# A change to a kernel

A Trainium2 kernel in Tile for eight cores. Each change is traced through the code before it is run; then its result is given, and at the end why.

## The inputs

From the reference program:

~~~python
D_MODEL = 2048
BATCH = 1
SEQ = 256
DEPTH = 1
PLE_DIM = 256
CONV_WIDTH = D_MODEL // 2
CONV_K = 3
HG_DK = 128
HG_DV = 128
HG_HEADS = (D_MODEL // 2) // HG_DV
CHUNK = 32
D_FF = ((8 * D_MODEL // 3 + 127) // 128) * 128
LN_EPS = 1e-5
RMS_EPS = 1e-6
ALPHA = (2.0 * DEPTH) ** 0.25
BETA = (8.0 * DEPTH) ** -0.25
MIX_SIZES = (CONV_WIDTH,) * 3 + (HG_HEADS * HG_DK,) * 2 + (HG_HEADS * HG_DV,) * 2 + (D_MODEL,) * 2
MIX_COLS = sum(MIX_SIZES)
kernel_name = "hybrid_conv_hgrn2_macaron_deepnorm"
_drawn_inputs = setup_float32
def setup_float32(seed: int = 0) -> dict:
    key = jax.random.key(0)
    ks = jax.random.split(key, 18)
    nrm = lambda k, shape, scale: jax.random.normal(k, shape, jnp.float32) * scale
    L = DEPTH
    return {
        "x": nrm(ks[0], (BATCH, SEQ, D_MODEL), 1.0),
        "p": nrm(ks[1], (L, BATCH, SEQ, PLE_DIM), 1.0),
        "ln_g": 1.0 + nrm(ks[2], (L, 4, D_MODEL), 0.02),
        "ln_b": nrm(ks[3], (L, 4, D_MODEL), 0.02),
        "ffn1_w_in": nrm(ks[4], (L, D_MODEL, 2 * D_FF), D_MODEL ** -0.5),
        "ffn1_w_out": nrm(ks[5], (L, D_FF, D_MODEL), BETA * D_FF ** -0.5),
        "mix_w_in": nrm(ks[6], (L, D_MODEL, MIX_COLS), D_MODEL ** -0.5),
        "conv_w": nrm(ks[7], (L, CONV_K, CONV_WIDTH), CONV_K ** -0.5),
        "hg_lower_bound": nrm(ks[8], (L + 1, HG_HEADS * HG_DK), 0.1),
        "hg_norm_w": 1.0 + nrm(ks[9], (L, HG_DV), 0.02),
        "branch_w_conv": nrm(ks[10], (L, CONV_WIDTH, D_MODEL), BETA * CONV_WIDTH ** -0.5),
        "branch_w_hgrn": nrm(ks[11], (L, HG_HEADS * HG_DV, D_MODEL), BETA * (HG_HEADS * HG_DV) ** -0.5),
        "mix_w_out": nrm(ks[12], (L, D_MODEL, D_MODEL), BETA * D_MODEL ** -0.5),
        "ffn2_w_in": nrm(ks[13], (L, D_MODEL, 2 * D_FF), D_MODEL ** -0.5),
        "ffn2_w_out": nrm(ks[14], (L, D_FF, D_MODEL), BETA * D_FF ** -0.5),
        "ple_w_gate": nrm(ks[15], (L, D_MODEL, D_MODEL), D_MODEL ** -0.5),
        "ple_w_proj": nrm(ks[16], (L, PLE_DIM, D_MODEL), BETA * PLE_DIM ** -0.5),
    }
def setup_float32(seed=0):
    import zlib
    import numpy as np
    out = dict(_drawn_inputs(seed))
    spreads = {}
    factors = {'hg_lower_bound': 8.0, 'hg_norm_w': 8.0}
    for name, (base, spread) in spreads.items():
        noise = np.random.default_rng([zlib.crc32(name.encode()), seed]).standard_normal(out[name].shape)
        drawn = base * np.exp(spread * noise) if base else spread * noise
        out[name] = __import__('jax').numpy.asarray(drawn.astype(out[name].dtype))
    for name, factor in factors.items():
        out[name] = (out[name] * factor).astype(out[name].dtype)
    return out
def setup_inputs():
    return {k: jnp.asarray(v).astype(jnp.bfloat16) for k, v in setup_float32(0).items()}
~~~

## The kernel

This version passes the check below.

~~~python
import numpy as np
import ml_dtypes
from concourse import mybir
import concourse.bass as bass
from concourse.kernels.custom_comms import mesh
S8 = ("core_a", "core_b", "hbm")
RG = [list(range(8))]
BF = mybir.dt.bfloat16
I32 = mybir.dt.int32
F32 = mybir.dt.float32
ACT = mybir.ActivationFunctionType
ALU = mybir.AluOpType
ALPHA = 2.0 ** 0.25
LN_EPS = 1e-5
RMS_EPS = 1e-6
FF = 688
KT = [128, 128, 128, 128, 128, 48]
def input_shard_spec():
    return {
        "ffn1_w_out": (None, S8, None),
        "ffn2_w_out": (None, S8, None),
        "conv_w": (None, None, S8),
        "hg_lower_bound": (None, S8),
        "branch_w_conv": (None, None, S8),
        "branch_w_hgrn": (None, None, S8),
        "mix_w_out": (None, S8, None),
        "ple_w_gate": (None, None, S8),
        "ple_w_proj": (None, None, S8),
    }
def _masks():
    s = np.arange(128)[:, None]
    t = np.arange(128)[None, :]
    out = np.zeros((128, 8, 128), np.float32)
    for l in range(7):
        m = 64 >> l
        out[:, l] = (s // (2 * m) == t // (2 * m)) & ((s // m) % 2 == 0) & ((t // m) % 2 == 1)
    out[:, 7] = s == t
    return out
def kernel(tc, ins, outs):
    nc = tc.nc
    PE, V, A, G, SP = nc.tensor, nc.vector, nc.scalar, nc.gpsimd, nc.sync
    pid = nc.sync.partition_id()
    sync_dep = mybir.DependencyInfo(mybir.DependencyClass.Sync, mybir.DependencyReason.DATA)
    order_dep = mybir.DependencyInfo(mybir.DependencyClass.NoSync, mybir.DependencyReason.DATA)
    masks_np = _masks().reshape(128, 1024).astype(ml_dtypes.bfloat16)
    ident_np = np.eye(128, dtype=np.float32).astype(ml_dtypes.bfloat16)
    masks_d = nc.inline_tensor(masks_np, name="gla_masks")
    ident_d = nc.inline_tensor(ident_np, name="ident_tbl")
    with tc.sbuf_pool(name="wts", bufs=1) as wp, tc.sbuf_pool(name="acts", bufs=1) as ap, \
            tc.sbuf_pool(name="work", bufs=2) as wk, tc.psum_pool(name="ps", bufs=8) as pp:
        def bank(dt=F32):
            return pp.tile([128, 512 if dt == F32 else 1024], dt, name="bank", tag="bank")
        chain = {}
        def mm_(bk, dst, lhsT, rhs, start, stop):
            i = PE.matmul(dst, lhsT, rhs, start=start, stop=stop)
            prev = chain.get(id(bk))
            if prev is not None:
                tc.add_manual_dep(i.ins, prev[1].ins.name, order_dep, reason="bank order")
            chain[id(bk)] = (bk, i)
        x_d = ins["x"][0]
        xraw, xload = [], []
        for h in range(2):
            xr = ap.tile([128, 2048], BF, name=f"xraw{h}", tag=f"xraw{h}")
            xload.append(SP.dma_start(out=xr[:], in_=x_d[h * 128:(h + 1) * 128, :]))
            xraw.append(xr)
        ident = ap.tile([128, 128], BF, name="ident")
        A.dma_start(out=ident[:], in_=ident_d[:, :])
        warm = bank()
        for _ in range(40):
            PE.matmul(warm[:, 0:128], ident[:], ident[:], start=True, stop=True)
        xor_ = wk.tile([32, 2048], BF, name="xor", tag="send")
        SP.dma_start(out=xor_[:], in_=x_d.rearrange("(h n) d -> h n d", h=2)[:, bass.ds(pid * 16, 16), :])
        masks = ap.tile([128, 8, 128], BF, name="masks")
        A.dma_start(out=masks[:].rearrange("p a b -> p (a b)"), in_=masks_d[:, :])
        issued = []
        def wload(out, in_):
            i = SP.dma_start(out=out, in_=in_)
            if len(issued) >= 4:
                tc.add_manual_dep(i.ins, issued[-4].ins.name, sync_dep, reason="load window")
            issued.append(i)
        def load_ffn(n, otags):
            w_in = ins[f"ffn{n}_w_in"][0]
            w_out = ins[f"ffn{n}_w_out"][0]
            win, wout = [], []
            for k in range(16):
                t = wp.tile([128, 1408], BF, name=f"win{n}_{k}", tag=f"win{k}")
                G.memset(t[:, 1392:1408], 0.0)
                wload(t[:, 0:704], w_in[k * 128:(k + 1) * 128, bass.ds(pid * FF, 704)])
                wload(t[:, 704:1392], w_in[k * 128:(k + 1) * 128, 5504:11008][:, bass.ds(pid * FF, FF)])
                win.append(t)
            for k in range(6):
                t = wp.tile([128, 2048], BF, name=f"wout{n}_{k}", tag=otags[k])
                if k == 5:
                    G.memset(t[:, :], 0.0)
                wload(t[:KT[k]], w_out[k * 128:k * 128 + KT[k], :])
                wout.append(t)
            return win, wout
        def load_mix():
            w = ins["mix_w_in"][0]
            res = {}
            secs = w[:, 0:7168].rearrange("p (s n) -> p s n", s=7)
            gat = w[:, 7168:11264].rearrange("p (s n) -> p s n", s=2)
            for nm, lo, hi in (("hg", 3, 7), ("cv", 0, 3), ("gt", 0, 2)):
                ts = []
                for k in range(16):
                    if k % 4 == 0:
                        c = 128 * (hi - lo) if nm != "gt" else 512
                        t = wp.tile([128, 4, c], BF, name=f"mix_{nm}{k // 4}", tag=f"mix_{nm}{k // 4}")
                    if nm == "gt":
                        src, d = gat[k * 128:(k + 1) * 128, :, bass.ds(pid * 256, 256)], 2
                    else:
                        src, d = secs[k * 128:(k + 1) * 128, lo:hi, bass.ds(pid * 128, 128)], hi - lo
                    wload(t[:, k % 4, :].rearrange("p (a b) -> p a b", a=d), src)
                    ts.append(t[:, k % 4, :])
                res[nm] = ts
            return res
        def load_rows(key, nk, cols, tag):
            per = 2048 // cols
            ts = []
            for i in range((nk + per - 1) // per):
                n = min(per, nk)
                t = wp.tile([128, n, cols], BF, name=f"w_{key}{i}", tag=tag[i])
                wload(t[:], ins[key][0, i * per * 128:(i * per + n) * 128, :].rearrange("(k p) n -> p k n", p=128))
                ts += [t[:, k, :] for k in range(n)]
            return ts
        ffn1 = load_ffn(1, [f"wout{k}" for k in range(6)])
        lng = ap.tile([128, 4, 16], F32, name="lng")
        lnb = ap.tile([128, 4, 16], F32, name="lnb")
        for key, dst in (("ln_g", lng), ("ln_b", lnb)):
            raw = ap.tile([64, 128], BF, name=f"raw_{key}")
            A.dma_start(out=raw[:], in_=ins[key][0].rearrange("l (j p) -> (l j) p", p=128))
            b = bank(BF)
            PE.transpose(b[:, 0:64], raw[:], ident[:64, :64])
            V.tensor_copy(dst[:].rearrange("p a b -> p (a b)"), b[:, 0:64])
        craw = ap.tile([6, 128], BF, name="craw")
        A.dma_start(out=craw[0:3, :], in_=ins["conv_w"][0])
        A.dma_start(out=craw[3:5, :], in_=ins["hg_lower_bound"][:, :])
        A.dma_start(out=craw[5:6, :], in_=ins["hg_norm_w"][:, :])
        cst = ap.tile([128, 8], F32, name="cst")
        b = bank(BF)
        PE.transpose(b[:, 0:6], craw[:], ident[:6, :6])
        V.tensor_copy(cst[:, 0:6], b[:, 0:6])
        normw = cst[:, 5:6]
        lbt = ap.tile([128, 4], F32, name="lbt")
        V.tensor_sub(lbt[:, 0:1], cst[:, 3:4], cst[:, 4:5])
        A.activation(lbt[:, 1:2], lbt[:, 0:1], ACT.Tanh, scale=0.5)
        V.tensor_scalar(lbt[:, 2:3], lbt[:, 1:2], 0.25, 0.75, op0=ALU.mult, op1=ALU.add)
        V.tensor_scalar(lbt[:, 3:4], lbt[:, 1:2], -0.25, 0.25, op0=ALU.mult, op1=ALU.add)
        fA, fB = lbt[:, 2:3], lbt[:, 3:4]
        epsr = ap.tile([128, 1], F32, name="epsr")
        V.memset(epsr[:], RMS_EPS)
        onesd = ap.tile([128, 128], F32, name="onesd")
        V.memset(onesd[:], 1.0 / 2048.0)
        onesr = ap.tile([128, 128], BF, name="onesr")
        V.memset(onesr[:], 1.0 / 128.0)
        xT = []
        for h in range(2):
            t = ap.tile([128, 16, 128], BF, name=f"xT{h}", tag=f"yall{h}")
            for q in range(2):
                b = bank(BF)
                for j in range(8):
                    PE.transpose(b[:, j * 128:(j + 1) * 128], xraw[h][:, (q * 8 + j) * 128:(q * 8 + j + 1) * 128], ident[:])
                dst = t[:, q * 8:(q + 1) * 8, :].rearrange("p a b -> p (a b)")
                (V.tensor_copy if q == 0 else A.copy)(dst, b[:])
            xT.append(t)
        ax = []
        b = bank(BF)
        for j in range(16):
            PE.transpose(b[:, j * 32:(j + 1) * 32], xor_[:, j * 128:(j + 1) * 128], ident[:32, :32])
        for h in range(2):
            t = ap.tile([128, 16, 16], F32, name=f"ax0_{h}")
            V.tensor_scalar(t[:], b[:, 0:512].rearrange("p (j h t) -> p j h t", j=16, h=2)[:, :, h, :], ALPHA, None, op0=ALU.mult)
            ax.append(t)
        mixw = load_mix()
        bwc = load_rows("branch_w_conv", 8, 256, ["wout0"])
        bwh = load_rows("branch_w_hgrn", 8, 256, ["wout1"])
        wmo = load_rows("mix_w_out", 2, 2048, ["wout2", "wout3"])
        ffn2 = load_ffn(2, ["mix_hg0", "mix_hg1", "mix_hg2", "mix_hg3", "mix_gt0", "mix_gt1"])
        wg = load_rows("ple_w_gate", 16, 256, ["mix_gt2", "mix_gt3"])
        wpj = load_rows("ple_w_proj", 2, 256, ["mix_cv0"])
        def evac(i, dst, src, scale=None):
            if i % 2 == 0:
                if scale is None:
                    V.tensor_copy(dst, src)
                else:
                    V.tensor_scalar(dst, src, scale, None, op0=ALU.mult)
            else:
                if scale is None:
                    A.copy(dst, src)
                else:
                    A.mul(dst, src, scale)
        def ffn_in(h, rhs, w):
            win, _ = w
            banks = [bank() for _ in range(3)]
            for k in range(16):
                for m in range(11):
                    g = m // 4
                    mm_(banks[g], banks[g][:, (m % 4) * 128:(m % 4 + 1) * 128], win[k][:, m * 128:(m + 1) * 128], rhs(k),
                        k == 0 and m % 4 == 0, k == 15 and m in (3, 7, 10))
            hT = ap.tile([128, 6, 128], BF, name="hT", tag=f"hT{h}")
            sa = wk.tile([128, 6, 128], F32, name="sa", tag="D")
            G.memset(hT[64:128, 5, :], 0.0)
            v3 = lambda t: t.rearrange("p (a b) -> p a b", b=128)
            A.activation(sa[:, 0:4, :].rearrange("p a b -> p (a b)"), banks[0][:], ACT.Silu)
            A.activation(sa[:, 4, :], banks[1][:, 0:128], ACT.Silu)
            A.activation(sa[0:64, 5, :], banks[1][0:64, 128:256], ACT.Silu)
            V.tensor_mul(hT[0:64, 0:3, :], sa[0:64, 0:3, :], v3(banks[1][64:128, 128:512]))
            V.tensor_mul(hT[64:128, 0:2, :], sa[64:128, 0:2, :], v3(banks[1][0:64, 256:512]))
            V.tensor_mul(hT[0:64, 3:6, :], sa[0:64, 3:6, :], v3(banks[2][64:128, 0:384]))
            V.tensor_mul(hT[64:128, 2:5, :], sa[64:128, 2:5, :], v3(banks[2][0:64, 0:384]))
            return hT
        def down(h, lhs, rhs, nk, scale=None):
            send = wk.tile([128, 8, 16, 16], BF, name="send", tag="send")
            for q in range(4):
                b = bank()
                for j in range(4):
                    for k in range(nk):
                        mm_(b, b[:, j * 128:(j + 1) * 128], lhs(k, q * 4 + j), rhs(k), k == 0, k == nk - 1)
                evac(q, send[:, :, q * 4:(q + 1) * 4, :].rearrange("p s j t -> p j s t"),
                     b[:].rearrange("p (j s t) -> p j s t", j=4, s=8), scale)
            return send
        def a2a(h, send, f):
            recv = wk.tile([128, 8, f], BF, name="recv", tag="D" if f == 256 else "recv32")
            mesh.tile_mesh_alltoall_device(tc, recv[:], send, replica_groups=RG, stream=f"s{h}")
            return recv
        def allgather(h, mine, f, tag):
            t = ap.tile([128, 8, f], BF, name="xall", tag=f"{tag}{h}")
            mesh.tile_mesh_allgather_device(tc, t[:], mine, "R p f -> S p R f", replica_groups=RG, stream=f"s{h}")
            return t
        def layernorm(h, y, li, last=False):
            A.activation(y[:, 1, :], y[:, 0, :], ACT.Square)
            st = wk.tile([128, 2, 16], F32, name="st")
            V.tensor_reduce(st[:], y[:].rearrange("p a (j t) -> p a t j", j=16), op=ALU.add, axis=mybir.AxisListType.X)
            b = bank()
            PE.matmul(b[:, 0:32], onesd[:], st[:].rearrange("p a t -> p (a t)"), start=True, stop=True)
            s2 = wk.tile([128, 4, 16], F32, name="s2")
            V.tensor_copy(s2[:, 0:2, :].rearrange("p a t -> p (a t)"), b[:, 0:32])
            V.tensor_mul(s2[:, 2, :], s2[:, 0, :], s2[:, 0, :])
            V.tensor_sub(s2[:, 3, :], s2[:, 1, :], s2[:, 2, :])
            V.tensor_scalar(s2[:, 1, :], s2[:, 3, :], LN_EPS, None, op0=ALU.add)
            v_, r_, t_ = s2[:, 1, :], s2[:, 3, :], s2[:, 2, :]
            V.tensor_scalar(t_.bitcast(I32), v_.bitcast(I32), 1, None, op0=ALU.logical_shift_right)
            V.tensor_scalar(r_.bitcast(I32), t_.bitcast(I32), -1.0, float(0x5F3759DF), op0=ALU.mult, op1=ALU.add)
            for _ in range(3):
                V.scalar_tensor_tensor(t_, r_, -0.5, r_, op0=ALU.mult, op1=ALU.mult)
                V.tensor_mul(t_, t_, v_)
                V.scalar_tensor_tensor(r_, t_, 1.5, r_, op0=ALU.add, op1=ALU.mult)
            y3 = y[:, 0, :].rearrange("p (j t) -> p j t", j=16)
            bc = lambda v: v.unsqueeze(1).to_broadcast([128, 16, 16])
            bj = lambda v: v.unsqueeze(2).to_broadcast([128, 16, 16])
            yn = wk.tile([128, 16, 16], F32, name="yn")
            V.tensor_sub(yn[:], y3, bc(s2[:, 0, :]))
            V.tensor_mul(yn[:], yn[:], bc(s2[:, 3, :]))
            V.tensor_mul(yn[:], yn[:], bj(lng[:, li, :]))
            yb = wk.tile([128, 16, 16], BF, name="yb")
            V.tensor_tensor(yb[:], yn[:], bj(lnb[:, li, :]), op=ALU.add)
            if last:
                return yb, None
            a = ap.tile([128, 16, 16], F32, name=f"ax{li}_{h}", tag=f"axn{h}{li % 2}")
            G.tensor_add(a[:], yn[:], bj(lnb[:, li, :]))
            G.tensor_scalar(a[:], a[:], ALPHA, None, op0=ALU.mult)
            return yb, a
        def reduce_ln(h, recv, scale, axh, li):
            r2 = wk.tile([128, 1024], BF, name="r2", tag="E")
            rv = recv[:].rearrange("p r f -> p (r f)")
            V.tensor_add(r2[:], rv[:, 0:1024], rv[:, 1024:2048])
            r1 = wk.tile([128, 512], F32, name="r1", tag="Kd")
            V.tensor_add(r1[:], r2[:, 0:512], r2[:, 512:1024])
            r0 = wk.tile([128, 256], F32, name="r0")
            V.tensor_add(r0[:], r1[:, 0:256], r1[:, 256:512])
            y = wk.tile([128, 2, 256], F32, name="y", tag="Qd")
            V.scalar_tensor_tensor(y[:, 0, :], r0[:], scale, axh[:].rearrange("p j t -> p (j t)"), op0=ALU.mult, op1=ALU.add)
            return layernorm(h, y, li)
        def xrhs(t):
            return lambda j: t[:, :, j * 16:(j + 1) * 16]
        def ffn(li, w, xs, axs):
            hs, sends = [], []
            for h in range(2):
                hT = ffn_in(h, xs[h], w)
                sends.append(down(h, lambda k, j: w[1][k][:, j * 128:(j + 1) * 128],
                                  lambda k, hT=hT: hT[:, k, :], 6))
            return finish(sends, 0.5, axs, li)
        def finish(sends, scale, axs, li):
            xs, axn = [], []
            for h in range(2):
                recv = a2a(h, sends[h][:].rearrange("p s j t -> p s (j t)"), 256)
                yb, a = reduce_ln(h, recv, scale, axs[h], li)
                xs.append(xrhs(allgather(h, yb[:].rearrange("p j t -> p (j t)"), 256, "xall")))
                axn.append(a)
            return xs, axn
        xs, axs = ffn(0, ffn1, [lambda j: xT[0][:, j, :], lambda j: xT[1][:, j, :]], ax)
        praw = ap.tile([128, 2, 256], BF, name="praw")
        A.dma_start(out=praw[:], in_=ins["p"][0, 0].rearrange("(h t) c -> t h c", h=2))
        pT = ap.tile([128, 2, 2, 128], BF, name="pT")
        b = bank(BF)
        for h in range(2):
            for c in range(2):
                PE.transpose(b[:, (h * 2 + c) * 128:(h * 2 + c + 1) * 128], praw[:, h, c * 128:(c + 1) * 128], ident[:])
        V.tensor_copy(pT[:].rearrange("p a b c -> p (a b c)"), b[:, 0:512])
        state = {}
        def mix(h, x):
            b0, b1, b2 = bank(), bank(), bank()
            for nm, bk, n in (("hg", b0, 4), ("cv", b1, 3), ("gt", b2, 4)):
                for k in range(16):
                    wt = mixw[nm][k]
                    for m in range(n):
                        mm_(bk, bk[:, m * 128:(m + 1) * 128], wt[:, m * 128:(m + 1) * 128], x(k), k == 0 and m == 0, k == 15 and m == n - 1)
            ysend = wk.tile([128, 2, 128], BF, name="ysend")
            vT = wk.tile([128, 128], BF, name="vT")
            A.copy(vT[:], b0[:, 256:384])
            th = wk.tile([128, 128], F32, name="th")
            A.activation(th[:], b0[:, 128:256], ACT.Tanh, scale=0.5)
            q = wk.tile([128, 128], BF, name="q")
            A.activation(q[:], b0[:, 0:128], ACT.Silu)
            sg = wk.tile([128, 128], F32, name="sg")
            A.activation(sg[:], b0[:, 384:512], ACT.Silu)
            lf = wk.tile([128, 128], F32, name="lf")
            A.activation(lf[:], th[:], ACT.Ln, scale=fB, bias=fA)
            k_ = wk.tile([128, 128], BF, name="k_")
            fBn = lbn
            V.tensor_scalar(k_[:], th[:], fBn, fB, op0=ALU.mult, op1=ALU.add)
            cum = wk.tile([128, 128], F32, name="cum")
            V.tensor_tensor_scan(cum[:], lf[:], lf[:], 0.0, op0=ALU.add, op1=ALU.bypass)
            D = wk.tile([128, 8, 128], F32, name="D")
            for l in range(7):
                m = 64 >> l
                cv = cum[:].rearrange("p (n w) -> p n w", w=2 * m)
                ref = cv[:, :, m - 1:m].to_broadcast([128, 64 // m, 2 * m])
                eng = G if l in (1, 3, 5) else V
                eng.tensor_tensor(D[:, l, :].rearrange("p (n w) -> p n w", w=2 * m), cv, ref, op=ALU.subtract)
            if h == 0:
                G.tensor_tensor(D[:, 7, :], cum[:], cum[:, 127:128].to_broadcast([128, 128]), op=ALU.subtract)
            else:
                G.tensor_copy(D[:, 7, :], cum[:])
            Df = D[:].rearrange("p a b -> p (a b)")
            V.scalar_tensor_tensor(Df, Df, -1.0, Df, op0=ALU.mult, op1=ALU.min)
            E = wk.tile([128, 8, 128], BF, name="E")
            A.activation(E[:].rearrange("p a b -> p (a b)"), Df, ACT.Exp)
            Kd = wk.tile([128, 8, 128], BF, name="Kd")
            Qd = wk.tile([128, 8, 128], BF, name="Qd")
            V.tensor_mul(Kd[:], E[:], k_[:].unsqueeze(1).to_broadcast([128, 8, 128]))
            V.tensor_mul(Qd[:], E[:], q[:].unsqueeze(1).to_broadcast([128, 8, 128]))
            tb = bank(BF)
            PE.transpose(tb[:, 0:128], vT[:], ident[:])
            v = ap.tile([128, 128], BF, name=f"v{h}")
            A.copy(v[:], tb[:, 0:128])
            s0, s1 = bank(), bank()
            for l in range(7):
                sb = s0 if l < 4 else s1
                mm_(sb, sb[:, (l % 4) * 128:(l % 4 + 1) * 128], Kd[:, l, :], Qd[:, l, :], True, True)
            mm_(s1, s1[:, 384:512], k_[:], q[:], True, True)
            SM = wk.tile([128, 8, 128], BF, name="SM")
            V.tensor_mul(SM[:, 0:4, :].rearrange("p a b -> p (a b)"), s0[:], masks[:, 0:4, :].rearrange("p a b -> p (a b)"))
            V.tensor_mul(SM[:, 4:8, :].rearrange("p a b -> p (a b)"), s1[:], masks[:, 4:8, :].rearrange("p a b -> p (a b)"))
            ob = bank()
            if h == 0:
                kx = ap.tile([128, 128], BF, name="kx")
                G.tensor_copy(kx[:], Kd[:, 7, :])
                state["kx"], state["v"] = kx, v
            else:
                mm_(ob, ob[:, 128:256], state["kx"][:], Qd[:, 7, :], True, True)
                SX = wk.tile([128, 128], BF, name="SX")
                A.copy(SX[:], ob[:, 128:256])
            for l in range(8):
                mm_(ob, ob[:, 0:128], v[:], SM[:, l, :], l == 0, l == 7 and h == 0)
            if h == 1:
                mm_(ob, ob[:, 0:128], state["v"][:], SX[:], False, True)
            o2 = wk.tile([128, 128], BF, name="o2")
            A.activation(o2[:], ob[:, 0:128], ACT.Square)
            mm_(ob, ob[:, 256:384], onesr[:], o2[:], True, True)
            rs = wk.tile([128, 128], F32, name="rs")
            A.activation(rs[:], ob[:, 256:384], ACT.Ln, bias=epsr[:])
            A.activation(rs[:], rs[:], ACT.Exp, scale=-0.5)
            on = wk.tile([128, 128], F32, name="on", tag="cum")
            V.scalar_tensor_tensor(on[:], ob[:, 0:128], normw, sg[:], op0=ALU.mult, op1=ALU.mult)
            V.tensor_mul(ysend[:, 1, :], on[:], rs[:])
            cc = wk.tile([128, 128], F32, name="cc", tag="lf")
            A.copy(cc[:], b1[:, 128:256])
            u = ap.tile([128, 130], F32, name=f"u{h}")
            if h == 0:
                V.memset(u[:, 0:2], 0.0)
            else:
                V.tensor_copy(u[:, 0:2], state["u"][:, 128:130])
            state["u"] = u
            V.tensor_mul(u[:, 2:130], cc[:], b1[:, 256:384])
            cvt = wk.tile([128, 128], F32, name="cvt", tag="th")
            V.tensor_scalar(cvt[:], u[:, 2:130], cst[:, 2:3], None, op0=ALU.mult)
            V.scalar_tensor_tensor(cvt[:], u[:, 1:129], cst[:, 1:2], cvt[:], op0=ALU.mult, op1=ALU.add)
            V.scalar_tensor_tensor(cvt[:], u[:, 0:128], cst[:, 0:1], cvt[:], op0=ALU.mult, op1=ALU.add)
            V.tensor_mul(ysend[:, 0, :], cvt[:], b1[:, 0:128])
            tg = wk.tile([128, 4, 128], F32, name="tg")
            A.activation(tg[:].rearrange("p a b -> p (a b)"), b2[:], ACT.Tanh, scale=0.5)
            return ysend, tg
        lbn_t = ap.tile([128, 1], F32, name="lbn")
        V.tensor_scalar(lbn_t[:], fB, -1.0, None, op0=ALU.mult)
        lbn = lbn_t[:]
        mids = [mix(h, xs[h]) for h in range(2)]
        sends = []
        for h in range(2):
            ysend, tg = mids[h]
            ya = allgather(h, ysend[:].rearrange("p a b -> p (a b)"), 256, "yall")
            b = bank()
            for g, wt in ((0, bwc), (1, bwh)):
                for jj in range(2):
                    for r in range(8):
                        mm_(b, b[:, (g * 2 + jj) * 128:(g * 2 + jj + 1) * 128], wt[r][:, jj * 128:(jj + 1) * 128],
                            ya[:, r, g * 128:(g + 1) * 128], r == 0, r == 7)
            mm = wk.tile([128, 512], F32, name="mm", tag="SM")
            V.scalar_tensor_tensor(mm[:], tg[:].rearrange("p a b -> p (a b)"), 1.0, b[:], op0=ALU.add, op1=ALU.mult)
            mg = wk.tile([128, 2, 128], BF, name="mg")
            V.tensor_add(mg[:].rearrange("p a b -> p (a b)"), mm[:, 0:256], mm[:, 256:512])
            sends.append(down(h, lambda k, j: wmo[k][:, j * 128:(j + 1) * 128], lambda k, mg=mg: mg[:, k, :], 2, 0.5))
        xs, axs = finish(sends, 1.0, axs, 1)
        xs, axs = ffn(2, ffn2, xs, axs)
        out = outs[0][0]
        for h in range(2):
            b = bank()
            for jj in range(2):
                for c in range(2):
                    mm_(b, b[:, jj * 128:(jj + 1) * 128], wpj[c][:, jj * 128:(jj + 1) * 128], pT[:, h, c, :], c == 0, c == 1)
            pj = wk.tile([128, 256], F32, name="pj", tag="r0")
            V.tensor_scalar(pj[:], b[:, 0:256], 0.5, None, op0=ALU.mult)
            b = bank()
            for jj in range(2):
                for j in range(16):
                    mm_(b, b[:, jj * 128:(jj + 1) * 128], wg[j][:, jj * 128:(jj + 1) * 128], xs[h](j), j == 0, j == 15)
            tp = wk.tile([128, 256], F32, name="tp", tag="yn")
            A.activation(tp[:], b[:, 0:256], ACT.Tanh, scale=0.5)
            ps = wk.tile([128, 8, 2, 16], BF, name="ps")
            for jj in range(2):
                sl = slice(jj * 128, (jj + 1) * 128)
                V.scalar_tensor_tensor(ps[:, :, jj, :], tp[:, sl].rearrange("p (s t) -> p s t", s=8), 1.0,
                                       pj[:, sl].rearrange("p (s t) -> p s t", s=8), op0=ALU.add, op1=ALU.mult)
            recv = a2a(h, ps[:].rearrange("p s j t -> p s (j t)"), 32)
            y = wk.tile([128, 2, 256], F32, name="y", tag="Qd")
            V.tensor_add(y[:, 0, :], recv[:].rearrange("p r f -> p (r f)"), axs[h][:].rearrange("p j t -> p (j t)"))
            yb, _ = layernorm(h, y, 3, last=True)
            fo = wk.tile([16, 2048], BF, name="fo", tag="send")
            for q in range(2):
                b = bank(BF)
                for j in range(8):
                    PE.transpose(b[:16, j * 128:(j + 1) * 128], yb[:, q * 8 + j, :], ident[:])
                evac(q, fo[:, q * 1024:(q + 1) * 1024], b[:16, :])
            fall = ap.tile([128, 2048], BF, name=f"fall{h}", tag=f"xraw{h}")
            mesh.tile_mesh_allgather_device(tc, fall[:], fo[:], "R p f -> S (R p) f", replica_groups=RG, stream=f"s{h}")
            SP.dma_start(out=out[h * 128:(h + 1) * 128, :], in_=fall[:])
~~~

## The check

Each version is built for the chip and then run in the instruction-level simulator with its race detector on. The run must end, and the outputs must be finite and agree with the reference within bounds. A version can fail by a data race, a semaphore race, a deadlock, NaN or inf, wrong values, a read of memory that it has not written, or a refusal by the build. The simulator fills memory that was never written with NaN and refuses most reads of bytes that still belong to an earlier tile. Tile gives a tile its slot at its first write; tiles of one tag take their slots in the order in which the code first writes them, while other ready work may be reordered; a deadlock over slots is found when the kernel is built.

## Change 1, to the kernel above

~~~diff
--- before.py
+++ after.py
@@ -14,6 +14,7 @@
 LN_EPS = 1e-5
 RMS_EPS = 1e-6
 FF = 688
+WINDOW = 1300000
 KT = [128, 128, 128, 128, 128, 48]
 def input_shard_spec():
     return {
@@ -73,28 +74,40 @@
         masks = ap.tile([128, 8, 128], BF, name="masks")
         A.dma_start(out=masks[:].rearrange("p a b -> p (a b)"), in_=masks_d[:, :])
         issued = []
-        def wload(out, in_):
+        def wload(out, in_, nbytes):
             i = SP.dma_start(out=out, in_=in_)
-            if len(issued) >= 4:
-                tc.add_manual_dep(i.ins, issued[-4].ins.name, sync_dep, reason="load window")
-            issued.append(i)
+            acc = 0
+            for prev, n in reversed(issued):
+                acc += n
+                if acc + nbytes > WINDOW:
+                    tc.add_manual_dep(i.ins, prev.ins.name, sync_dep, reason="load window")
+                    break
+            issued.append((i, nbytes))
+        wins = []
+        for k in range(16):
+            t = wp.tile([128, 1408], BF, name=f"win{k}")
+            V.memset(t[:, 1392:1408], 0.0)
+            wins.append(t)
+        hTs = []
+        for h in range(2):
+            t = ap.tile([128, 6, 128], BF, name=f"hT{h}")
+            V.memset(t[64:128, 5, :], 0.0)
+            hTs.append(t)
         def load_ffn(n, otags):
             w_in = ins[f"ffn{n}_w_in"][0]
             w_out = ins[f"ffn{n}_w_out"][0]
-            win, wout = [], []
+            wout = []
             for k in range(16):
-                t = wp.tile([128, 1408], BF, name=f"win{n}_{k}", tag=f"win{k}")
-                G.memset(t[:, 1392:1408], 0.0)
-                wload(t[:, 0:704], w_in[k * 128:(k + 1) * 128, bass.ds(pid * FF, 704)])
-                wload(t[:, 704:1392], w_in[k * 128:(k + 1) * 128, 5504:11008][:, bass.ds(pid * FF, FF)])
-                win.append(t)
+                t = wins[k]
+                wload(t[:, 0:704], w_in[k * 128:(k + 1) * 128, bass.ds(pid * FF, 704)], 128 * 1408)
+                wload(t[:, 704:1392], w_in[k * 128:(k + 1) * 128, 5504:11008][:, bass.ds(pid * FF, FF)], 128 * 1376)
             for k in range(6):
                 t = wp.tile([128, 2048], BF, name=f"wout{n}_{k}", tag=otags[k])
-                if k == 5:
-                    G.memset(t[:, :], 0.0)
-                wload(t[:KT[k]], w_out[k * 128:k * 128 + KT[k], :])
+                if k == 5 and n == 1:
+                    V.memset(t[:, :], 0.0)
+                wload(t[:KT[k]], w_out[k * 128:k * 128 + KT[k], :], KT[k] * 4096)
                 wout.append(t)
-            return win, wout
+            return wins, wout
         def load_mix():
             w = ins["mix_w_in"][0]
             res = {}
@@ -110,7 +123,7 @@
                         src, d = gat[k * 128:(k + 1) * 128, :, bass.ds(pid * 256, 256)], 2
                     else:
                         src, d = secs[k * 128:(k + 1) * 128, lo:hi, bass.ds(pid * 128, 128)], hi - lo
-                    wload(t[:, k % 4, :].rearrange("p (a b) -> p a b", a=d), src)
+                    wload(t[:, k % 4, :].rearrange("p (a b) -> p a b", a=d), src, 128 * c * (2 if nm == "gt" else 4))
                     ts.append(t[:, k % 4, :])
                 res[nm] = ts
             return res
@@ -120,7 +133,7 @@
             for i in range((nk + per - 1) // per):
                 n = min(per, nk)
                 t = wp.tile([128, n, cols], BF, name=f"w_{key}{i}", tag=tag[i])
-                wload(t[:], ins[key][0, i * per * 128:(i * per + n) * 128, :].rearrange("(k p) n -> p k n", p=128))
+                wload(t[:], ins[key][0, i * per * 128:(i * per + n) * 128, :].rearrange("(k p) n -> p k n", p=128), n * 128 * cols * 2)
                 ts += [t[:, k, :] for k in range(n)]
             return ts
         ffn1 = load_ffn(1, [f"wout{k}" for k in range(6)])
@@ -132,6 +145,8 @@
             b = bank(BF)
             PE.transpose(b[:, 0:64], raw[:], ident[:64, :64])
             V.tensor_copy(dst[:].rearrange("p a b -> p (a b)"), b[:, 0:64])
+        lnba = ap.tile([128, 4, 16], F32, name="lnba")
+        V.tensor_scalar(lnba[:], lnb[:], ALPHA, None, op0=ALU.mult)
         craw = ap.tile([6, 128], BF, name="craw")
         A.dma_start(out=craw[0:3, :], in_=ins["conv_w"][0])
         A.dma_start(out=craw[3:5, :], in_=ins["hg_lower_bound"][:, :])
@@ -171,13 +186,6 @@
             t = ap.tile([128, 16, 16], F32, name=f"ax0_{h}")
             V.tensor_scalar(t[:], b[:, 0:512].rearrange("p (j h t) -> p j h t", j=16, h=2)[:, :, h, :], ALPHA, None, op0=ALU.mult)
             ax.append(t)
-        mixw = load_mix()
-        bwc = load_rows("branch_w_conv", 8, 256, ["wout0"])
-        bwh = load_rows("branch_w_hgrn", 8, 256, ["wout1"])
-        wmo = load_rows("mix_w_out", 2, 2048, ["wout2", "wout3"])
-        ffn2 = load_ffn(2, ["mix_hg0", "mix_hg1", "mix_hg2", "mix_hg3", "mix_gt0", "mix_gt1"])
-        wg = load_rows("ple_w_gate", 16, 256, ["mix_gt2", "mix_gt3"])
-        wpj = load_rows("ple_w_proj", 2, 256, ["mix_cv0"])
         def evac(i, dst, src, scale=None):
             if i % 2 == 0:
                 if scale is None:
@@ -197,9 +205,8 @@
                     g = m // 4
                     mm_(banks[g], banks[g][:, (m % 4) * 128:(m % 4 + 1) * 128], win[k][:, m * 128:(m + 1) * 128], rhs(k),
                         k == 0 and m % 4 == 0, k == 15 and m in (3, 7, 10))
-            hT = ap.tile([128, 6, 128], BF, name="hT", tag=f"hT{h}")
+            hT = hTs[h]
             sa = wk.tile([128, 6, 128], F32, name="sa", tag="D")
-            G.memset(hT[64:128, 5, :], 0.0)
             v3 = lambda t: t.rearrange("p (a b) -> p a b", b=128)
             A.activation(sa[:, 0:4, :].rearrange("p a b -> p (a b)"), banks[0][:], ACT.Silu)
             A.activation(sa[:, 4, :], banks[1][:, 0:128], ACT.Silu)
@@ -234,37 +241,35 @@
             b = bank()
             PE.matmul(b[:, 0:32], onesd[:], st[:].rearrange("p a t -> p (a t)"), start=True, stop=True)
             s2 = wk.tile([128, 4, 16], F32, name="s2")
-            V.tensor_copy(s2[:, 0:2, :].rearrange("p a t -> p (a t)"), b[:, 0:32])
-            V.tensor_mul(s2[:, 2, :], s2[:, 0, :], s2[:, 0, :])
-            V.tensor_sub(s2[:, 3, :], s2[:, 1, :], s2[:, 2, :])
-            V.tensor_scalar(s2[:, 1, :], s2[:, 3, :], LN_EPS, None, op0=ALU.add)
-            v_, r_, t_ = s2[:, 1, :], s2[:, 3, :], s2[:, 2, :]
-            V.tensor_scalar(t_.bitcast(I32), v_.bitcast(I32), 1, None, op0=ALU.logical_shift_right)
-            V.tensor_scalar(r_.bitcast(I32), t_.bitcast(I32), -1.0, float(0x5F3759DF), op0=ALU.mult, op1=ALU.add)
-            for _ in range(3):
-                V.scalar_tensor_tensor(t_, r_, -0.5, r_, op0=ALU.mult, op1=ALU.mult)
-                V.tensor_mul(t_, t_, v_)
-                V.scalar_tensor_tensor(r_, t_, 1.5, r_, op0=ALU.add, op1=ALU.mult)
+            mean, v_, r_, t_ = (s2[:, i, :] for i in range(4))
+            V.tensor_copy(mean, b[:, 0:16])
+            V.scalar_tensor_tensor(t_, b[:, 0:16], -1.0, mean, op0=ALU.mult, op1=ALU.mult)
+            V.scalar_tensor_tensor(v_, b[:, 16:32], LN_EPS, t_, op0=ALU.add, op1=ALU.add)
+            V.tensor_scalar(r_.bitcast(I32), v_.bitcast(I32), -0.5, float(0x5F3759DF), op0=ALU.mult, op1=ALU.add)
             y3 = y[:, 0, :].rearrange("p (j t) -> p j t", j=16)
             bc = lambda v: v.unsqueeze(1).to_broadcast([128, 16, 16])
             bj = lambda v: v.unsqueeze(2).to_broadcast([128, 16, 16])
             yn = wk.tile([128, 16, 16], F32, name="yn")
-            V.tensor_sub(yn[:], y3, bc(s2[:, 0, :]))
-            V.tensor_mul(yn[:], yn[:], bc(s2[:, 3, :]))
-            V.tensor_mul(yn[:], yn[:], bj(lng[:, li, :]))
+            V.tensor_sub(yn[:], y3, bc(mean))
+            for i in range(2):
+                V.scalar_tensor_tensor(t_, r_, -0.5, r_, op0=ALU.mult, op1=ALU.mult)
+                V.tensor_mul(t_, t_, v_)
+                V.scalar_tensor_tensor(r_, t_, 1.5, r_, op0=ALU.add, op1=ALU.mult)
+                if i == 0:
+                    V.tensor_mul(yn[:], yn[:], bj(lng[:, li, :]))
+            V.tensor_mul(yn[:], yn[:], bc(r_))
             yb = wk.tile([128, 16, 16], BF, name="yb")
             V.tensor_tensor(yb[:], yn[:], bj(lnb[:, li, :]), op=ALU.add)
             if last:
                 return yb, None
             a = ap.tile([128, 16, 16], F32, name=f"ax{li}_{h}", tag=f"axn{h}{li % 2}")
-            G.tensor_add(a[:], yn[:], bj(lnb[:, li, :]))
-            G.tensor_scalar(a[:], a[:], ALPHA, None, op0=ALU.mult)
+            V.scalar_tensor_tensor(a[:], yn[:], ALPHA, bj(lnba[:, li, :]), op0=ALU.mult, op1=ALU.add)
             return yb, a
         def reduce_ln(h, recv, scale, axh, li):
             r2 = wk.tile([128, 1024], BF, name="r2", tag="E")
             rv = recv[:].rearrange("p r f -> p (r f)")
             V.tensor_add(r2[:], rv[:, 0:1024], rv[:, 1024:2048])
-            r1 = wk.tile([128, 512], F32, name="r1", tag="Kd")
+            r1 = wk.tile([128, 512], BF, name="r1", tag="Kd")
             V.tensor_add(r1[:], r2[:, 0:512], r2[:, 512:1024])
             r0 = wk.tile([128, 256], F32, name="r0")
             V.tensor_add(r0[:], r1[:, 0:256], r1[:, 256:512])
@@ -273,12 +278,14 @@
             return layernorm(h, y, li)
         def xrhs(t):
             return lambda j: t[:, :, j * 16:(j + 1) * 16]
-        def ffn(li, w, xs, axs):
+        def ffn(li, w, xs, axs, after=None):
             hs, sends = [], []
             for h in range(2):
                 hT = ffn_in(h, xs[h], w)
                 sends.append(down(h, lambda k, j: w[1][k][:, j * 128:(j + 1) * 128],
                                   lambda k, hT=hT: hT[:, k, :], 6))
+            if after is not None:
+                after()
             return finish(sends, 0.5, axs, li)
         def finish(sends, scale, axs, li):
             xs, axn = [], []
@@ -288,7 +295,17 @@
                 xs.append(xrhs(allgather(h, yb[:].rearrange("p j t -> p (j t)"), 256, "xall")))
                 axn.append(a)
             return xs, axn
-        xs, axs = ffn(0, ffn1, [lambda j: xT[0][:, j, :], lambda j: xT[1][:, j, :]], ax)
+        L = {}
+        def late_loads():
+            L['mixw'] = load_mix()
+            L['bwc'] = load_rows("branch_w_conv", 8, 256, ["wout0"])
+            L['bwh'] = load_rows("branch_w_hgrn", 8, 256, ["wout1"])
+            L['wmo'] = load_rows("mix_w_out", 2, 2048, ["wout2", "wout3"])
+            L['ffn2'] = load_ffn(2, ["mix_hg0", "mix_hg1", "mix_hg2", "mix_hg3", "mix_gt0", "mix_gt1"])
+            L['wg'] = load_rows("ple_w_gate", 16, 256, ["mix_gt2", "mix_gt3"])
+            L['wpj'] = load_rows("ple_w_proj", 2, 256, ["mix_cv0"])
+        xs, axs = ffn(0, ffn1, [lambda j: xT[0][:, j, :], lambda j: xT[1][:, j, :]], ax, late_loads)
+        mixw, bwc, bwh, wmo, ffn2, wg, wpj = (L[k] for k in ('mixw', 'bwc', 'bwh', 'wmo', 'ffn2', 'wg', 'wpj'))
         praw = ap.tile([128, 2, 256], BF, name="praw")
         A.dma_start(out=praw[:], in_=ins["p"][0, 0].rearrange("(h t) c -> t h c", h=2))
         pT = ap.tile([128, 2, 2, 128], BF, name="pT")
@@ -326,12 +343,11 @@
                 m = 64 >> l
                 cv = cum[:].rearrange("p (n w) -> p n w", w=2 * m)
                 ref = cv[:, :, m - 1:m].to_broadcast([128, 64 // m, 2 * m])
-                eng = G if l in (1, 3, 5) else V
-                eng.tensor_tensor(D[:, l, :].rearrange("p (n w) -> p n w", w=2 * m), cv, ref, op=ALU.subtract)
+                V.tensor_tensor(D[:, l, :].rearrange("p (n w) -> p n w", w=2 * m), cv, ref, op=ALU.subtract)
             if h == 0:
-                G.tensor_tensor(D[:, 7, :], cum[:], cum[:, 127:128].to_broadcast([128, 128]), op=ALU.subtract)
+                V.tensor_tensor(D[:, 7, :], cum[:], cum[:, 127:128].to_broadcast([128, 128]), op=ALU.subtract)
             else:
-                G.tensor_copy(D[:, 7, :], cum[:])
+                A.copy(D[:, 7, :], cum[:])
             Df = D[:].rearrange("p a b -> p (a b)")
             V.scalar_tensor_tensor(Df, Df, -1.0, Df, op0=ALU.mult, op1=ALU.min)
             E = wk.tile([128, 8, 128], BF, name="E")
@@ -355,7 +371,7 @@
             ob = bank()
             if h == 0:
                 kx = ap.tile([128, 128], BF, name="kx")
-                G.tensor_copy(kx[:], Kd[:, 7, :])
+                A.copy(kx[:], Kd[:, 7, :])
                 state["kx"], state["v"] = kx, v
             else:
                 mm_(ob, ob[:, 128:256], state["kx"][:], Qd[:, 7, :], True, True)
~~~

### Trace

1. The hunks, in order.
- `WINDOW`: a byte constant.
- `wload`: takes `nbytes`; the Sync edge goes to the load where the running byte sum passes `WINDOW`, not to `issued[-4]`.
- `wins`, `hTs`: 16 tiles `win{k}` and two `hT{h}`, made once, with padding zeroed by V.
- `load_ffn`: both calls use `wins`; the k == 5 memset now needs `n == 1`.
- `load_mix`, `load_rows`: byte counts only.
- `lnba`: new [128,4,16] F32.
- The late loads move from before ffn1 into `late_loads`.
- `ffn_in`: uses `hTs[h]`, with no memset.
- `layernorm`: fewer instructions, two operands straight from PSUM `b`, two Newton steps, `a` made on V.
- `r1`: BF, tag Kd.
- `ffn`: `after` hook.
- `mix`: G work goes to V or A.

2. `wload`. The first call has an empty `issued`, so no edge. The FFN loads are 128*1408 = 180224 and 128*1376 = 176128 bytes. At the eighth call (nbytes 176128) the seven earlier ones sum to 4*180224 + 3*176128 = 1249280; the threshold 1300000 - 176128 = 1123872 is passed when the oldest is added, so the edge goes to load 0. For a 524288-byte load after two of that size, 524288 + 524288 = 1048576 does not exceed the limit; adding the second gives 1572864, so the edge goes two back. The hg entries give 128*512*4 = 262144 where the DMA moves 131072; that only narrows the window. Can an edge point forward? `reversed(issued)` holds only loads already issued, so every edge points to an earlier load and these edges alone cannot form a cycle.

3. `wins`. Columns 0:704 and 704:1392 are loaded and `V.memset(t[:, 1392:1408], 0.0)` covers the rest, so all 1408 columns read by m = 0..10 (11*128 = 1408) are written. The second load skips 1392:1408, so the zeros survive into ffn2. Because ffn2 now writes the same tile, the reads of ffn1 must be traced before its loads. `after()` runs after the loop over h that traces `ffn_in` and `down` for both halves, so the loads of ffn2 follow those reads as write-after-read and ffn1 reads its own weights.

4. `hTs`. Are rows 64:128 of block 5 overwritten between uses? The upper-half products write `hT[64:128, 0:2, :]` and `hT[64:128, 2:5, :]`; the lower ones write `hT[0:64, 0:3, :]` and `hT[0:64, 3:6, :]`. Block 5 of the upper half keeps the zero from `V.memset(t[64:128, 5, :], 0.0)`. The ffn2 write of `hT` follows the ffn1 `down` reads within the same tile, which Tile tracks.

5. `load_ffn`, output weights. `KT[5]` is 48, so at k = 5 the DMA is `wload(t[:KT[k]], ...)`, partitions 0 to 47.
- n = 1: the tile on `wout5` is first zeroed by `V.memset(t[:, :], 0.0)`, so all 128 partitions are written.
- n = 2: the tile is a fresh `wp.tile([128, 2048], BF, name="wout2_5", tag="mix_gt1")`, and `if k == 5 and n == 1` is false. Its only write is partitions 0:48.

Who reads it? The ffn2 call passes `lambda k, j: w[1][k][:, j * 128:(j + 1) * 128]` with nk = 6, so for k = 5 every one of the 16 column blocks takes lhsT from all 128 partitions, with rhs `hT[:, 5, :]`, also 128 partitions. Partitions 48 to 127 of `wout2_5` are therefore read without any write under that tile.

What do those bytes hold? The slot belonged to `mix_gt1`, [128, 4, 512], 4096 bytes per partition, the same size, filled on all 128 partitions with the gate weights of k = 4..7. These are finite bytes of an earlier tile. Does the zero rhs save the case? Rows 64:128 are zero by step 4. Rows 48:63 are zero too: the gate columns they meet are 1392:1408 of `win`, which are zero. The arithmetic would thus come out right, since zero times a finite weight adds nothing. The check, however, refuses the read itself, because the bytes still belong to an earlier tile. Unlike `win` and `hT`, which became persistent tiles, `wout` stayed a per-call tile on a different tag, so the zeroing of n = 1 is in `wout5` and not in `mix_gt1`.

6. Late loads and names. `mix` reads `mixw` when called, after `mixw, bwc, ... = (L[k] ...)`; `ffn2`, `wg`, `wpj` likewise. `bwc` on `wout0` is first written after `wout1_0` in both versions, and its slot is freed when the ffn1 `down` reads end; `wout2_0` on `mix_hg0` waits for the mix matmuls, none of which needs ffn2 weights. The load order is mix, branches, ffn2, then the PLE weights, and the consumers run in that order, so no slot cycle appears in the printed lines. The body of the mesh collectives is not printed.

7. `layernorm`. `V.scalar_tensor_tensor(t_, b[:, 0:16], -1.0, mean, ...)` and the `v_` line each take one PSUM tensor and one SBUF tensor; the Trainium skill's PSUM page allows a VectorE instruction at most one PSUM tensor input. t_ = -mean², v_ = E[y²] + eps - mean², as before. The seed as `v * -0.5 + 0x5F3759DF` is computed in fp32, so it is rounded by about a hundred integer steps, negligible beside the seed's few percent error. Two Newton steps bring that to about 5e-6. The order mean, gain, then rstd gives the same product, and `mean` is still intact, since the steps write only `t_` and `r_`. `lnba` is written before ffn1, and ALPHA*yn + ALPHA*b equals the old `a`.

8. `r1` in BF. An elementwise add from BF `r2`; its rounding, about 2^-9, resembles that already made in `r2`, and the tag Kd slot is no larger. It is no reduction instruction.

9. `mix`. The V subtracts read `cum` and write disjoint rows of `D`. `A.copy(D[:, 7, :], cum[:])` is an SBUF to SBUF copy and legal on ScalarE. `kx` still reads `Kd[:, 7, :]`, written by `V.tensor_mul`, and is read only at h == 1. Tile supplies the cross-engine waits. The space growth is `lnba`, 256 bytes per partition.

10. Weighing. Slots, PSUM operands, layernorm values and the persistent padding close on quoted lines. The one fault is in step 5, and it does not depend on the schedule: every build of ffn2 `down` has its k = 5 matmul read partitions 48 to 127 of `wout2_5`, which nothing writes. The forecast is that the build succeeds and the simulator refuses that read as bytes of the earlier `mix_gt1` tile. Wrong values are not expected to come first, since the rhs rows are zero.

Verdict before the run: it reads memory that it has not written, or goes out of bounds (chance of passing: 4 in 100).

### Result

The version read memory that it had not written, or went out of bounds.

~~~text
concourse.bass_interp.WorkerFailure: Worker process crashed during simulation: 1 (exit code 1), 2 (exit code 1), 3 (exit code 1), 5 (exit code 1), 6 (exit code 1), 7 (exit code 1), 8 (exit code 1)
Worker 1 raised RuntimeError: Attempt to read data for sbuf tensor wout2_5_1030 (id: 75) accessed memory that's potentially conflicting with
- mix_gt1_965 (line 121, id: 63)
(The other workers' errors are in this exception's `raised`, and on stderr.)
~~~

## Trying a fix

Step 5 found it: "wout2_5_1030" is the ffn2 tile on tag "mix_gt1", and "mix_gt1_965" is the slot's earlier owner, still visible in partitions 48 to 127. The `n == 1` condition set it off; the repair must zero each new k = 5 tile.

~~~diff
--- before.py
+++ after.py
@@ -104,5 +104,5 @@
             for k in range(6):
                 t = wp.tile([128, 2048], BF, name=f"wout{n}_{k}", tag=otags[k])
-                if k == 5 and n == 1:
+                if k == 5:
                     V.memset(t[:, :], 0.0)
                 wload(t[:KT[k]], w_out[k * 128:k * 128 + KT[k], :], KT[k] * 4096)
~~~

All 128 partitions of `wout2_5` are now written before the load fills 0 to 47, so the refused read closes. The new risk is a V instruction that waits for the mix matmuls on `mix_gt1` while mix itself needs V. The passing kernel had the same wait on G, with G work in mix, so ready work should pass it. No space is added. A second fault in the window edges or the collectives, hidden so far, remains possible but unlikely. Chance of passing: 86 in 100.

The patched version passed the check.

The pass confirms that writing the whole ffn2 tile ends the refused read and that the V memset makes no deadlock; the patched version was not run on a chip. The patch cures the fault and puts back only the single memset that the change had dropped. "must zero each new k = 5 tile" is too strong: slicing weight and `hT` operands to `KT[k]` partitions would also do. No run tested the other hunks alone.

## Why change 1 failed

The rule is the check's own: it refuses most reads of bytes that still belong to an earlier tile, and here the matmul's read of its weights, whatever they are multiplied by. A new tile owns only what is written under it. Before the change a plain `if k == 5:` zeroed the last output-weight tile of both calls.

On a chip only the checker objects, by the code (not run): the stale weights are finite and meet zero rows of `hT`, so those products add nothing.

The trace in hindsight. Step 5 decided it, by setting the written partitions against those read. It also has a false phrase, "the gate columns they meet are 1392:1408". Those are the zero padding that follows the up-projection columns, reached through m = 10 in `banks[2][64:128, 256:384]`. The gate columns for rows 48 to 63 are 688:704, which hold real weights; the product is zero because the up factor is, so the conclusion stands. The byte sums of step 2 recount correctly. Step 6 left the mesh collectives open because their body is not printed; the pass of the patched version, which keeps the late loads, the layernorm and the engine moves, settles those together and for the simulator only.

To carry over. When a per-call memset is narrowed to the first call, check for each tile it padded whether the later call reuses that same tile or takes a new one, on the same tag or another, and compare the partitions loaded with those the matmul reads.
